# A change to a kernel

A Trainium2 kernel in raw Bass. Each change is traced through the code before it is run; then its result is given, and at the end why.

## The inputs

From the reference program:

~~~python
D_MODEL = 1024
BATCH = 1
SEQ = 256
DEPTH = 2
ROPE_THETA = 500000.0
NORM_EPS = 1e-6
QBLOCK = 128
N_BRANCH = 3
MLA_HEADS = 8
MLA_NOPE = 64
MLA_ROPE = 32
MLA_V = 64
MLA_Q_RANK = 384
MLA_KV_RANK = 256
HEAD_DIM = 64
PARTIAL_ROT_DIM = HEAD_DIM // 4
DIL_CONFIGS = ((128, 1), (512, 4), (2048, 16))
DIL_GROUPS = len(DIL_CONFIGS)
DIL_HEADS = 6
DIFF_HEADS = 4
D_FF = 2816
CONV_WIDTH = 3
GATE_COLS = N_BRANCH * D_MODEL
MLA_COLS = MLA_Q_RANK + MLA_KV_RANK + MLA_ROPE
DIL_COLS = DIL_GROUPS * 3 * DIL_HEADS * HEAD_DIM
DIFF_COLS = 3 * DIFF_HEADS * 2 * HEAD_DIM
IN_COLS = GATE_COLS + MLA_COLS + DIL_COLS + DIFF_COLS
SPLITS = [GATE_COLS, GATE_COLS + MLA_COLS, GATE_COLS + MLA_COLS + DIL_COLS]
MLA_OUT = MLA_HEADS * MLA_V
DIL_OUT = DIL_HEADS * HEAD_DIM
DIFF_OUT = DIFF_HEADS * 2 * HEAD_DIM
kernel_name = 'hybrid_mla_dilated_diff_encoder'
_drawn_inputs = setup_inputs
def setup_inputs(seed: int = 0) -> dict:
    key = jax.random.key(seed)
    ks = jax.random.split(key, 24)
    f32 = jnp.float32
    def nrm(k, shape, scale):
        return jax.random.normal(k, shape, f32) * scale
    def gain(k, n):
        return 1.0 + 0.02 * jax.random.normal(k, (DEPTH, n), f32)
    x = jax.random.normal(ks[0], (BATCH, SEQ, D_MODEL), f32)
    positions = jnp.arange(SEQ, dtype=jnp.int32)[None, :] + jax.random.randint(ks[1], (BATCH, 1), 0, 1024, dtype=jnp.int32)
    return {
        'x': x,
        'positions': positions,
        'attn_pre_norm': gain(ks[2], D_MODEL),
        'w_in': nrm(ks[3], (DEPTH, D_MODEL, IN_COLS), D_MODEL ** -0.5),
        'mla_q_norm': gain(ks[4], MLA_Q_RANK),
        'mla_w_uq': nrm(ks[5], (DEPTH, MLA_Q_RANK, MLA_HEADS * (MLA_NOPE + MLA_ROPE)), MLA_Q_RANK ** -0.5),
        'mla_kv_norm': gain(ks[6], MLA_KV_RANK),
        'mla_w_ukv': nrm(ks[7], (DEPTH, MLA_KV_RANK, MLA_HEADS * (MLA_NOPE + MLA_V)), MLA_KV_RANK ** -0.5),
        'diff_lambda': nrm(ks[8], (DEPTH, 4, HEAD_DIM), 0.1),
        'diff_subln': gain(ks[9], 2 * HEAD_DIM),
        'w_branch_mla': nrm(ks[10], (DEPTH, MLA_OUT, D_MODEL), MLA_OUT ** -0.5),
        'w_branch_dil': nrm(ks[11], (DEPTH, DIL_OUT, D_MODEL), DIL_OUT ** -0.5),
        'w_branch_diff': nrm(ks[12], (DEPTH, DIFF_OUT, D_MODEL), DIFF_OUT ** -0.5),
        'w_out': nrm(ks[13], (DEPTH, D_MODEL, D_MODEL), D_MODEL ** -0.5),
        'attn_post_norm': gain(ks[14], D_MODEL),
        'ffn_pre_norm': gain(ks[15], D_MODEL),
        'w_up': nrm(ks[16], (DEPTH, D_MODEL, 2 * D_FF), D_MODEL ** -0.5),
        'ffn_conv': nrm(ks[17], (DEPTH, CONV_WIDTH, 2 * D_FF), CONV_WIDTH ** -0.5),
        'w_down': nrm(ks[18], (DEPTH, D_FF, D_MODEL), D_FF ** -0.5),
        'ffn_post_norm': gain(ks[19], D_MODEL),
    }
def setup_inputs(seed=0):
    import zlib
    import numpy as np
    out = dict(_drawn_inputs(seed))
    spreads = {}
    factors = {'mla_q_norm': 8.0,
     'mla_kv_norm': 8.0,
     'ffn_post_norm': 3.623,
     'diff_lambda': 3.863,
     'diff_subln': 8.0}
    for name, (base, spread) in spreads.items():
        noise = np.random.default_rng([zlib.crc32(name.encode()), seed]).standard_normal(out[name].shape)
        drawn = base * np.exp(spread * noise) if base else spread * noise
        out[name] = __import__('jax').numpy.asarray(drawn.astype(out[name].dtype))
    for name, factor in factors.items():
        out[name] = (out[name] * factor).astype(out[name].dtype)
    return out
~~~

## The kernel

This version passes the check below. Parts that the changes do not touch are left out, as marked.

~~~python
from contextlib import ExitStack
import math
import numpy as np
import concourse.bass as bass
from concourse import mybir
F32 = mybir.dt.float32
F32R = mybir.dt.float32r
BF16 = mybir.dt.bfloat16
I32 = mybir.dt.int32
ALU = mybir.AluOpType
ACT = mybir.ActivationFunctionType
AX = mybir.AxisListType
P = 128
D = 1024
SEQ = 256
DEPTH = 2
NT = SEQ // P
KD = D // P
EPS = 1e-6
MLA_H, NOPE, ROPE, MLA_V = 8, 64, 32, 64
QK_M = NOPE + ROPE
# ... lines 22 to 25 left out
D_FF = 2816
# ... lines 27 to 30 left out
MLA_SCALE = float(QK_M) ** -0.5
SCALE = float(HD) ** -0.5
MASKED = -(2.0 ** 100)
# ... lines 34 to 43 stand in the diff
    for c in range(2):
        pieces += [("mla", c, k, 4, 336) for k in (0, 4)]
    pieces += [("diff", 0, k, 4, 512) for k in (0, 4)]
    pieces += [("diff", 1, 0, 4, 512), ("uq", 0, 0, 3, 384), ("diff", 1, 4, 4, 512), ("uq", 1, 0, 3, 384)]
    pieces += [("diff", 2, 0, 4, 512), ("ukv", 0, 0, 2, 512), ("diff", 2, 4, 4, 512), ("ukv", 1, 0, 2, 512)]
# ... lines 49 to 57 left out
    for u in range(NU + 1):
        if u < NU:
            pieces += [("up", 2 * u, 0, 8, 256), ("up", 2 * u + 1, 0, 8, 256)]
        if u > 0:
            pieces += [("down", u - 1, 0, 2, 1024)]
    return pieces
PIECES = plan_pieces()
NPIECE = len(PIECES)
# ... lines 66 to 72 stand in the diff
    if kind in ("uq", "ukv") or (k0 + nk == 8 and ((kind == "diff" and c < 2) or (kind == "dil" and c % 3 < 2))):
        return 2
# ... lines 75 to 78 left out
def plan_steps():
# ... lines 80 to 128 left out
    assert not waiting
    s.append(("tp", 26))
    w()
    s.append(("tp", 27))
    w()
    s.append(("pv", 10))
    while n < PIECES.index(("out", 0, 0, 4, 512)):
        w()
# ... lines 137 to 143 stand in the diff
    return s
STEPS = plan_steps()
# ... lines 146 to 152 left out
    for n, (kind, c, k0, nk, cols) in enumerate(PIECES):
# ... lines 154 to 162 left out
TILES, FIRST_TILE = plan_tiles()
NTILE = len(TILES)
assert NTILE % NB == 0
BY_DVE = ("bmla", "bdiff", "bdil", "out", "down")
GROUP_END = {}
# ... lines 168 to 172 left out
        GROUP_END[_m] = _n
NFULL = NTILE - len(GROUP_END)
def completing_piece(m):
    kind, c = TILES[m][0:2]
    return max(n for n, x in enumerate(PIECES) if x[0] == kind and (kind == "down" or x[1] == c))
DONE_ORDER = sorted(range(NTILE), key=lambda m: (completing_piece(m), m))
def full_count(m):
    return sum(1 for x in DONE_ORDER[:DONE_ORDER.index(m) + 1] if x not in GROUP_END)
def emptied(n):
    who = "dve" if TILES[n][0] in BY_DVE else "act"
    if TILES[n][0] in ("out", "down"):
# ... lines 184 to 189 stand in the diff
          if kind in ("uq", "ukv") or (kind == "diff" and c < 2) or (kind == "dil" and c % 3 < 2)]
STAGE_OF = {n: s for s, n in enumerate(STAGED)}
# ... lines 192 to 200 stand in the diff
    out, rest = [], 2 * math.pi
    for _ in range(3):
# ... lines 203 to 210 left out
def build_trunk(nc, a, out):
    with ExitStack() as ctx:
        def sb(name, shape, dt=F32, scope=ctx):
            return scope.enter_context(nc.sbuf_tensor(name, shape, dt))
        def sem(name):
            return ctx.enter_context(nc.semaphore(name))
        sb("pad_512", [P, 96])
# ... lines 218 to 226 stand in the diff
        cosT = sb("cosT", [P, NT, 16])
        sinT = sb("sinT", [P, NT, 16])
        par_all = sb("par_all", [P, DEPTH, NPAR])
# ... lines 230 to 237 left out
        roots = sb("roots", [P, 6])
        sb("pad_512_b", [P, 32])
        with ExitStack() as one:
# ... lines 241 to 244 left out
            mla_seq = sb("mla_seq", [P, NT, 704], scope=one)
# ... lines 246 to 255 left out
        with ExitStack() as two:
# ... lines 257 to 260 left out
            merged = sb("merged", [P, NT, D], scope=two)
            sb("pad_merged", [P, 256], scope=two)
            sb("pad_two", [P, NT * DIL_G * 384 + SRING * 512], scope=two)
            xn = sb("x_normed", [P, NT, D], scope=two)
# ... lines 265 to 286 left out
        bank = [ctx.enter_context(nc.psum_tensor(f"bank{i}", [P, 512], F32)) for i in range(8)]
# ... lines 288 to 300 left out
        rinv = small[:, 48:52]
        rstd_attn = small[:, 52:54]
# ... lines 303 to 309 stand in the diff
        turn_full, turn_hi, turn_emptied = sem("turn_full"), sem("turn_hi"), sem("turn_emptied")
        t_full, t_emptied = sem("t_full"), sem("t_emptied")
        score_full, max_done, exp_done, probs_ready = sem("score_full"), sem("max_done"), sem("exp_done"), sem("probs_ready")
        o_full, o_hi, o_emptied = sem("o_full"), sem("o_hi"), sem("o_emptied")
        diff_rows, diff_hi, diff_lo = sem("diff_rows"), sem("diff_hi"), sem("diff_lo")
        squares, rstd_done = sem("squares"), sem("rstd_done")
        ffn_squares, xn_done = sem("ffn_squares"), sem("xn_done")
        lat_squares, lat_normed = sem("lat_squares"), sem("lat_normed")
        attn_means, latent_means, latent_roots = sem("attn_means"), sem("latent_means"), sem("latent_roots")
        head_means, head_roots = sem("head_means"), sem("head_roots")
        means_ready, roots_ready = sem("means_ready"), sem("roots_ready")
        merged_ready = sem("merged_ready")
        post_squares, x_ready = sem("post_squares"), sem("x_ready")
        conv_mid, conv_done = sem("conv_mid"), sem("conv_done")
        gelu_done, g_ready, g_hi_done, g_lo_done = sem("gelu_done"), sem("g_ready"), sem("g_hi_done"), sem("g_lo_done")
        gain_landed = sem("gain_landed")
        x_landed = sem("x_landed")
        positions_landed, parameters_landed, par_turned = sem("positions_landed"), sem("parameters_landed"), sem("par_turned")
        attn_gain_landed = sem("attn_gain_landed")
        lambda_landed = sem("lambda_landed")
        ident_ready, distance_ready, class_ready, masks_ready = sem("ident_ready"), sem("distance_ready"), sem("class_ready"), sem("masks_ready")
# ... lines 331 to 339 left out
        def weight_source(l, kind, c, k0, nk, cols):
            if kind in ("mla", "diff", "dil", "gate"):
                c0 = {"mla": MLA0 + 336 * c, "diff": DIFF0 + 512 * c, "dil": DIL0 + 384 * c, "gate": 512 * c}[kind]
                src = a["w_in"]
            elif kind == "uq":
                src, c0 = a["mla_w_uq"], 384 * c
            elif kind == "ukv":
                src, c0 = a["mla_w_ukv"], 512 * c
            elif kind in ("bmla", "bdil", "bdiff"):
                src, c0 = a["w_branch_" + kind[1:]], 0
            elif kind == "out":
                src, c0 = a["w_out"], 512 * c
            elif kind == "up":
                src, c0 = a["w_up"], (c % 2) * D_FF + 256 * (c // 2)
            else:
# ... lines 355 to 363 stand in the diff
            return cols.rearrange("p (r j) -> p r j", r=4)
        def own_order2(cols):
            return cols.rearrange("p (c j r) -> p c r j", c=2, r=4)
        def by_class2(cols):
            return cols.rearrange("p (c r j) -> p c r j", c=2, r=4)
        def class_rows(dram):
            view = dram[0].rearrange("(j r) d -> r j d", r=4)
# ... lines 371 to 379 stand in the diff
                    s = slice(h * 512, h * 512 + 512)
                    part, t_of, dst = class_rows(out)[2 * t + r_odd]
                    eng.wait_ge(x_ready, X_START + 8 * DEPTH - 4 + 2 * t + h + 1)
                    eng.dma_start(dst[:, s], x[part, t_of, s]).then_inc(out_landed, 16)
        block = ctx.enter_context(nc.Block())
        @block.sync
        def _(sp):
            for t in range(NT):
                for h in range(2):
# ... lines 389 to 403 stand in the diff
        def _(pool):
            nc.gpsimd.memset(ident[:], 0.0)
# ... lines 406 to 432 left out
            def rope(view, heads, first, half, t):
                step = 16 // half
# ... lines 435 to 446 left out
            for l in range(DEPTH):
# ... lines 448 to 486 left out
                for j in range(6):
                    pool.wait_ge(means_ready, l * 6 + (j + 1))
                    nc.gpsimd.tensor_tensor(roots[:, j:j + 1], mean_squares[:, j:j + 1], minus_half[:], ALU.pow).then_inc(roots_ready, 1)
        @block.scalar
        def _(act):
            act.sem_inc(t_emptied, BASE)
# ... lines 493 to 501 left out
                nc.scalar.activation(cosT[:], turns[:], ACT.Sin).then_inc(tables, 1)
            def lambda_exps():
# ... lines 504 to 513 stand in the diff
                if n == 0:
                    act.wait_ge(rstd_done, l + 1)
                src = bank[n % NB]
                wait_tile(act, l, n)
                if n in STAGE_OF:
# ... lines 519 to 521 left out
                    dst = stage[:, s % SRING, :]
# ... lines 523 to 541 left out
            def empty_t(l, key):
# ... lines 543 to 546 left out
                if what == "tq":
                    kind, c, h, t = TILES[STAGED[i]]
                    rows = slice(t * P, (t + 1) * P)
                    if kind == "uq" or kind == "ukv":
                        dst = (mla_qT if kind == "uq" else mla_kT)[0:QK_M, 4 * c:4 * c + 4, rows]
                        nc.scalar.activation(dst, T_BANK[0:QK_M, :].rearrange("p (h q) -> p h q", h=4), ACT.Copy,
                                             scale=MLA_SCALE if kind == "uq" else 1.0).then_inc(t_emptied, 1)
                    elif kind == "diff":
                        dst = (diff_qT if c == 0 else diff_kT)[:, :, rows]
                        nc.scalar.activation(dst, T_BANK[:].rearrange("p (h q) -> p h q", h=4), ACT.Copy,
                                             scale=SCALE if c == 0 else 1.0).then_inc(t_emptied, 1)
                    else:
                        dst = (dil_qT if c % 3 == 0 else dil_kT)[:, :, c // 3, rows]
                        nc.scalar.activation(dst, T_BANK[:, 0:384].rearrange("p (h q) -> p h q", h=3), ACT.Copy,
                                             scale=SCALE if c % 3 == 0 else 1.0).then_inc(t_emptied, 1)
                elif what == "tp":
                    if i < 16:
                        g, qt, part = i // 2, i % 2, 0
                        freed = g - 4
                    else:
                        pair, qt, part = dil_place(i)
# ... lines 568 to 575 left out
                    else:
                        nc.scalar.activation(probsT[:, slot, :, qt * P:qt * P + P], T_BANK[:].rearrange("p (b q) -> p b q", b=4),
                                             ACT.Copy).then_inc(t_emptied, 1)
                else:
                    nc.scalar.activation(diff_o[:, i, :], T_BANK[:], ACT.Copy, scale=par_all[:, l, G_SUB:G_SUB + 1]).then_inc(t_emptied, 1)
                    act.wait_ge(t_emptied, BASE + l * NTB + (n + 1))
                    nc.scalar.activation(diff_oT[:, 0, :, i * P:i * P + P], diff_o[:, i, :].rearrange("p (h q) -> p h q", h=4),
                                         ACT.Copy).then_inc(diff_hi, 1)
            def empty_turn(l, what):
# ... lines 585 to 588 left out
                for b, (k0, nk) in enumerate(TURN_BANKS[what]):
# ... lines 590 to 592 left out
                    if what == "attn" and l == 0 and b == 3:
                        split_hi(l, 1)
                    act.wait_ge(turn_full, l * NTURN + (m + 1))
                    src = bank[4 + b]
                    if what == "merged":
# ... lines 598 to 610 stand in the diff
                act.wait_ge(x_ready, X_START + l * 8)
                for t in range(NT):
                    last = nc.scalar.activation(xn[:, t, :], x[:, t, :], ACT.Square, scale=1.0 / 32, accum_out=ss[:, 2 * t:2 * t + 1])
                last.then_inc(squares, 1)
            def post_square(l, which, t, h):
                wait_tile(act, l, post_tile(which, t, h))
                nc.scalar.activation(xn[:, t, h * 512:h * 512 + 512], bank[post_tile(which, t, h) % NB][:], ACT.Square, scale=1.0 / 32,
                                     accum_out=ss[:, 4 + 2 * t + h:5 + 2 * t + h]).then_inc(post_squares, 1)
            def pre_square(l, t):
                for h in range(2):
                    act.wait_ge(x_ready, l * 8 + (X_START + 2 * t + h + 1))
# ... lines 622 to 632 stand in the diff
                for step in STEPS:
                    what = step[0]
                    if what == "pre":
# ... lines 636 to 640 left out
                    elif what == "lambda":
                        act.dma_start(post_gain[:], a["attn_post_norm"][l, :].partition_broadcast(P)).then_inc(gain_landed, 16)
                        if l == 0:
# ... lines 644 to 659 stand in the diff
                                post_square(l, 1, t, h)
                    elif what == "latent":
# ... lines 662 to 687 left out
                    elif what == "pv":
                        g = step[1]
                        if g < 4 or g >= 8:
                            act.wait_ge(o_full, l * NPV + (g + 1))
                            if g < 4:
                                nc.scalar.activation(mla_oT[:, g, 0, :], O_BANK[:, 0:SEQ], ACT.Copy).then_inc(o_hi, 1)
                            else:
                                nc.scalar.activation(dil_oT[:, g - 8, 0, :], O_BANK[:, 0:SEQ], ACT.Copy).then_inc(o_hi, 1)
# ... lines 696 to 709 stand in the diff
                                ch = 22 * b + 2 * u + j
                                last = nc.scalar.activation(conv[:, u % 2, b, j * SEQ:(j + 1) * SEQ],
                                                            bank[4 + c % 4][:, j * SEQ:(j + 1) * SEQ], ACT.Copy,
                                                            scale=par_all[:, l, 44 + ch:45 + ch])
                            last.then_inc(conv_mid, 1)
                            if c % 2 == 1:
                                act.wait_ge(conv_done, BASE + l * 2 * NU + c)
# ... lines 717 to 723 stand in the diff
                            for m in range(f, f + tiles_of(n)):
                                empty_tile(l, m)
            store_rows(act, 1)
# ... lines 727 to 733 stand in the diff
            V.memset(table_seed[:], 0.0).then_inc(seeded, 1)
            inv = np.power(500000.0, -np.arange(0, ROPE, 2, dtype=np.float64) / ROPE).astype(np.float32)
# ... lines 736 to 738 left out
            V.tensor_copy(par_all[:, :, PRE_A:PRE_A + 8], bank[0][:, 0:16].rearrange("p (l c) -> p l c", l=DEPTH)).then_inc(par_ready, 1)
# ... lines 740 to 766 left out
            def other_classes():
# ... lines 768 to 772 left out
                V.tensor_scalar(other_class, other_class, 0.0, MASKED, ALU.is_gt, ALU.mult).then_inc(class_ready, 1)
# ... lines 774 to 785 left out
            def lambda_parameters():
                dve.wait_ge(lam_exps, 1)
                for l in range(DEPTH):
                    V.tensor_scalar(par_all[:, l, G_SUB:G_SUB + 1], par_all[:, l, G_SUB:G_SUB + 1], 1.0 - lambda_init(l), None, ALU.mult)
# ... lines 790 to 799 stand in the diff
                    if what == "attn" and l == 0 and b == 1:
                        split_lo(l, 0)
                    if what == "attn" and l == 0 and b == 3:
                        split_lo(l, 1)
                    dve.wait_ge(turn_hi, l * NTURN + (m + 1))
                    src = bank[4 + b]
                    if what == "merged":
                        last = V.scalar_tensor_tensor(out=hT_lo[:, k0:k0 + 2, :], in0=src[:].rearrange("p (k q) -> p k q", k=2), scalar=0.5,
# ... lines 808 to 821 stand in the diff
                    dve.wait_ge(t_full, l * NTB + (T_OF[("tp", 2 * p - 1)] + 1))
                    if p == 8:
# ... lines 824 to 890 left out
            def mean(key, first):
                V.tensor_scalar(mean_squares[:, ROOT[key]:ROOT[key] + 1], ss[:, first:first + 1], ss[:, first + 1:first + 2], EPS,
                                ALU.add, ALU.add).then_inc(means_ready, 1)
# ... lines 894 to 908 left out
            def empty_branch(l, n):
                kind = PIECES[n][0]
                f = first_of(n)
                for m in range(f, f + 4):
                    h, t = TILES[m][2:4]
                    s = slice(h * 512, h * 512 + 512)
                    g0 = {"bmla": 0, "bdil": D, "bdiff": 2 * D}[kind] + h * 512
# ... lines 916 to 927 left out
            for l in range(DEPTH):
                if l:
                    split_lo(l, 0)
                for step in STEPS:
# ... lines 932 to 941 left out
                    elif what == "lambda" and l == 0:
                        lambda_sums()
# ... lines 944 to 951 stand in the diff
                        for t in range(NT):
# ... lines 953 to 961 stand in the diff
                            if t == 0:
                                dve.wait_ge(gain_landed, (l * 2 + 2) * 16)
# ... lines 964 to 987 left out
                    elif what == "td":
                        t = step[1]
                        dve.wait_ge(diff_hi, l * 2 + (t + 1))
                        V.tensor_tensor(diff_oT[:, 1, :, t * P:t * P + P], diff_o[:, t, :].rearrange("p (h q) -> p h q", h=4),
                                        diff_oT[:, 0, :, t * P:t * P + P].bitcast(F32), ALU.subtract).then_inc(diff_lo, 1)
# ... lines 993 to 999 stand in the diff
                        elif kind == "out" and c == 0 and k0 == 4:
                            dve.wait_ge(gain_landed, (l * 2 + 1) * 16)
                            for t in range(NT):
                                post_gained(l, 0, t, 0)
                        elif kind == "up":
                            u, b = c // 2, c % 2
                            dve.wait_ge(conv_mid, l * 2 * NU + (c + 1))
                            for j in range(2):
                                ch = 22 * b + 2 * u + j
                                o = j * SEQ
                                cv, src = conv[:, u % 2, b, :], bank[4 + c % 4]
# ... lines 1011 to 1019 left out
                            if c % 2 == 1:
                                dve.drain()
                                dve.wait_ge(gelu_done, l * NU + (u + 1))
                                V.tensor_tensor(conv[:, u % 2, 1, :], conv[:, u % 2, 1, :], conv[:, u % 2, 0, :], ALU.mult).then_inc(g_ready, 1)
                                dve.wait_ge(g_hi_done, l * NU + (u + 1))
                                V.tensor_tensor(by_class2(g_lo[:, u % 2, :]), own_order2(conv[:, u % 2, 1, :]),
                                                by_class2(g_hi[:, u % 2, :].bitcast(F32)), ALU.subtract).then_inc(g_lo_done, 1)
# ... lines 1027 to 1033 stand in the diff
                    PE.transpose(into, ident[:], ident[:])
            keep_clock(WARM_UP, bank[7][:, 0:P])
# ... lines 1036 to 1052 left out
            def rows(hi, lo, k, t):
                return hi[:, k, t * P:(t + 1) * P], lo[:, k, t * P:(t + 1) * P]
            def lhs_of(kind, c, k, t):
# ... lines 1056 to 1065 left out
                if kind == "bdil":
                    return dil_oT[:, k, 0, t * P:(t + 1) * P], dil_oT[:, k, 1, t * P:(t + 1) * P]
# ... lines 1068 to 1080 stand in the diff
                    pe.wait_ge(hi_done, 1)
                    for kk, t in left[0:4]:
                        wait_turned(0, "mla", 0, kk)
# ... lines 1084 to 1095 stand in the diff
                    if (kk, t) == (7, 0):
                        last.then_inc(tile_full, 1)
                last.then_inc(piece_used, 1)
            def use_piece(l, n):
                if l == 0 and n < 2:
# ... lines 1101 to 1119 stand in the diff
                    last.then_inc(piece_used, 1)
                    return
                halves = 2 if cols == 1024 else 1
                width = cols // halves
# ... lines 1124 to 1130 left out
                if kind == "bmla" or kind == "bdil":
                    pe.wait_ge(o_emptied, BASE + l * NPV + (4 if kind == "bmla" else NPV))
                if kind == "bdiff":
                    pe.wait_ge(diff_lo, l * 2 + 2)
                for m in range(f, f + NT * halves):
                    h, t = TILES[m][2:4]
                    if start:
                        if m >= NB:
# ... lines 1139 to 1141 left out
                            else:
                                pe.wait_ge(tile_emptied_dve, BASE + l * N_DVE + count)
# ... lines 1144 to 1150 stand in the diff
                            if m == f:
                                wait_turned(l, kind, c, kk)
                            last = passes(bank[m % NB][:, 0:width], lhs_of(kind, c, kk, t),
                                          hi[:, k, h * 512:h * 512 + width], lo[:, k, h * 512:h * 512 + width],
                                          start and k == 0 and part == parts[0], stop and k == p_nk - 1 and part == n)
                        if m == f + NT * halves - 1:
                            last.then_inc(piece_used, 1)
                    if stop and m not in GROUP_END:
                        last.then_inc(tile_full, 1)
            def turn(l, what):
                before = TURN_BEFORE[what]
                if what == "attn":
                    pe.wait_ge(conv_done, BASE + l * 2 * NU)
                else:
                    pe.wait_ge(turn_emptied, l * NTURN + before)
# ... lines 1166 to 1168 left out
                if what == "merged":
                    pe.wait_ge(o_emptied, BASE + l * NPV + NPV)
                    pe.wait_ge(t_emptied, BASE + l * NTB + NTB)
# ... lines 1172 to 1176 left out
                for b, t in order:
                    k0, nk = banks[b]
                    h = b // 2
                    if b == 0 and what in WAITS and (l or what != "attn"):
                        keep_clock(WAITS[what][t], bank[7][:, 3 * P:4 * P])
                    if b % 2 == 0:
# ... lines 1183 to 1193 stand in the diff
                    if t == NT - 1:
# ... lines 1195 to 1200 stand in the diff
                if key == ("tq", 0):
                    pe.wait_ge(turn_emptied, l * NTURN + 7)
                return t_bank(n)
            def wait_heads(l, i):
# ... lines 1205 to 1211 left out
                pe.wait_ge(t_emptied, BASE + l * NTB + (last + 1))
            def scores(l, p):
# ... lines 1214 to 1235 left out
                else:
                    pair, qt = dil_place(2 * p)[0:2]
                    q = slice(qt * P, qt * P + P)
                    for g in range(DIL_G):
                        cols = slice(0, SEQ) if g == 0 else slice(P + g * P, 2 * P + g * P)
# ... lines 1241 to 1246 left out
            def products(l, g):
# ... lines 1248 to 1265 left out
                else:
                    pair = g - 8
# ... lines 1268 to 1280 left out
            for l in range(DEPTH):
                for step in STEPS:
                    what = step[0]
                    if what == "turn":
# ... lines 1285 to 1290 stand in the diff
                        scores(l, step[1])
                    elif what == "pv":
                        products(l, step[1])
                    elif what == "tq":
                        s = step[1]
                        T_BANK = wait_t(l, step)
# ... lines 1297 to 1306 left out
                    elif what == "tp":
                        i = step[1]
                        T_BANK = wait_t(l, step)
# ... lines 1310 to 1320 left out
ROOT = {key: j for j, key in enumerate(((0, 0), ("pre", 0), (0, 1), ("pre", 1), (1, 0), (1, 1)))}
def post_tile(which, t, h):
    return NTILE - 4 + 2 * t + h if which else NTILE - 8 + 2 * h + t
def first_of(n):
    kind, c = PIECES[n][0:2]
# ... lines 1326 to 1346 left out
~~~

## The check

Each version is built for the chip and then run in the instruction-level simulator with its race detector on. The run must end, and the outputs must be finite and agree with the reference within bounds. A version can fail by a data race, a semaphore race, a deadlock, NaN or inf, wrong values, a read of memory that it has not written, or a refusal by the build. The simulator fills memory that was never written with NaN and refuses most reads of bytes that still belong to an earlier tile.

## Change 1, to the kernel above

~~~diff
--- before.py
+++ after.py
@@ -34,10 +34,11 @@
 NB = 4
 X_START = 4
 BASE = 1
-WAITS = {"attn": (4, 14, 22), "ffn": (12, 24, 6)}
+WAITS = {"attn": (4, 14, 22)}
 WARM_UP = 12
 WARM_UP_LOAD = 14
-RING = 3
+HI_RING = 4
+LOW_RING = 5
 NU = D_FF // 256
 def plan_pieces():
     pieces = []
@@ -66,7 +67,6 @@
 OUT0 = PIECES.index(("out", 0, 0, 4, 512))
 UP0 = PIECES.index(("up", 0, 0, 8, 256))
 JOINED = [PIECES.index(("bdil", 0, 0, 2, 1024)), PIECES.index(("out", 1, 0, 4, 512))]
-assert NPIECE % RING == 0
 K_TOTAL = {"mla": 8, "diff": 8, "uq": 3, "ukv": 2, "dil": 8, "gate": 8, "bmla": 4, "bdiff": 4, "bdil": 3, "out": 8}
 def staged_by(n):
     kind, c, k0, nk, _ = PIECES[n]
@@ -137,7 +137,7 @@
     s.append(("turn", "merged"))
     for _ in range(4):
         w()
-    s += [("mid",), ("turn", "ffn")]
+    s.append(("mid",))
     while n < NPIECE:
         w()
     s.append(("end",))
@@ -184,6 +184,8 @@
         while n + 1 < NTILE and TILES[n + 1][0] == TILES[n][0]:
             n += 1
     return who, sum(1 for m in DONE_ORDER[:DONE_ORDER.index(n) + 1] if (TILES[m][0] in BY_DVE) == (who == "dve"))
+def emptied_by_dve(m):
+    return sum(1 for x in DONE_ORDER[:DONE_ORDER.index(m) + 1] if TILES[x][0] in BY_DVE)
 N_DVE = sum(1 for x in TILES if x[0] in BY_DVE)
 N_ACT = NTILE - N_DVE
 STAGED = [n for n, (kind, c, h, t) in ((n, TILES[n]) for n in DONE_ORDER)
@@ -192,9 +194,9 @@
 NSTAGE = len(STAGED)
 SRING = 4
 TURN_BANKS = {"attn": [(0, 2), (2, 2), (4, 2), (6, 2)], "merged": [(0, 2), (2, 2), (4, 2), (6, 2)],
-              "ffn": [(0, 2), (2, 2), (4, 2), (6, 2)], "latent": [(0, 2), (2, 2), (4, 1)]}
+              "latent": [(0, 2), (2, 2), (4, 1)]}
 TURN_BEFORE = {"attn": 0, "latent": 4, "merged": 7, "ffn": 11}
-NTURN = 15
+NTURN = 19
 NPAR = 3 * FT * 2 + 22 + 1
 PRE_A, PRE_F, G_Q, G_KV, G_SUB, LAM = 132, 140, 148, 151, 153, 154
 def pieces_2pi():
@@ -218,9 +220,10 @@
         x = sb("x_rows", [P, NT, D])
         hT_hi = sb("hT_hi", [P, KD, SEQ], F32R)
         hT_lo = sb("hT_lo", [P, KD, SEQ], F32R)
-        raw = sb("w_raw", [P, RING, 2048])
-        w_hi = sb("w_hi", [P, RING, 2048], F32R)
-        w_lo = sb("w_lo", [P, RING, 2048], F32R)
+        with ExitStack() as under:
+            raw = sb("w_raw", [P, LOW_RING, 2048], scope=under)
+        w_low = sb("w_low", [P, LOW_RING, 2048], F32R)
+        w_hi = sb("w_hi", [P, HI_RING, 2048], F32R)
         post_gain = sb("post_gain", [P, D])
         ident = sb("ident", [P, P])
         mask = sb("mask", [P, NT, 512], BF16)
@@ -303,7 +306,7 @@
         half_rstd = small[:, 54:56]
         distance = rope_a[:, 0:P].bitcast(I32)
         other_class = rope_b[:, 0:P]
-        raw_landed = [sem(f"raw_landed{i}") for i in range(RING)]
+        raw_landed = [sem(f"raw_landed{i}") for i in range(LOW_RING)]
         hi_done, lo_done, piece_used = sem("hi_done"), sem("lo_done"), sem("piece_used")
         tile_full, tile_emptied_act, tile_emptied_dve = sem("tile_full"), sem("tile_emptied_act"), sem("tile_emptied_dve")
         roped = sem("roped")
@@ -355,9 +358,12 @@
                 src, c0, k0 = a["w_down"], 0, 2 * c
             view = src.rearrange("l (k p) n -> l p k n", p=P)
             return view[l, :, k0:k0 + nk, c0:c0 + cols]
-        def cut(buf, n):
+        def flat(buf, l, n):
             nk, cols = PIECES[n][3:5]
-            return buf[:, n % RING, 0:nk * cols].rearrange("p (k n) -> p k n", k=nk)
+            ring = HI_RING if buf is w_hi else LOW_RING
+            return buf[:, (l * NPIECE + n) % ring, 0:nk * cols]
+        def cut(buf, l, n):
+            return flat(buf, l, n).rearrange("p (k n) -> p k n", k=PIECES[n][3])
         def own_order(cols):
             return cols.rearrange("p (j r) -> p r j", r=4)
         def by_class(cols):
@@ -371,9 +377,13 @@
             return [(slice(64 * (r % 2), 64 * (r % 2) + 64), r // 2, view[r]) for r in range(4)]
         def wait_tile(eng, l, m):
             if m in GROUP_END:
-                eng.wait_ge(piece_used, l * NPIECE + (RING + GROUP_END[m] + 1))
+                eng.wait_ge(piece_used, l * NPIECE + (HI_RING + GROUP_END[m] + 1))
             else:
                 eng.wait_ge(tile_full, l * NFULL + full_count(m))
+        def turned_bank(t, k):
+            return bank[(0 if t == 0 else 6) + k // 4][:, (k % 4) * P:(k % 4 + 1) * P]
+        def tile_tokens(cols, t):
+            return cols.rearrange("p (j r) -> p j r", r=4)[:, :, 2 * t:2 * t + 2]
         def store_rows(eng, r_odd):
             for t in range(NT):
                 for h in range(2):
@@ -389,15 +399,15 @@
                     sp.dma_start(x[64 * h:64 * h + 64, t, :], tokens[h, :, t, :]).then_inc(x_landed, 16)
             for l in range(DEPTH):
                 for n, piece in enumerate(PIECES):
-                    if l or n >= RING:
-                        sp.wait_ge(lo_done, l * NPIECE + (n + 1))
-                    if l == 0 and n == RING + 3:
+                    if l or n >= LOW_RING:
+                        sp.wait_ge(piece_used, l * NPIECE + (HI_RING + n + 1 - LOW_RING))
+                    if l == 0 and n == 6:
                         for gain in GAINS[1:]:
                             sp.dma_start(*gain_rows(*gain)).then_inc(parameters_landed, 16)
                         sp.dma_start(par_rows[:, 0:3 * DEPTH, :],
                                      a["ffn_conv"].rearrange("l t (c p) -> c (l t) p", p=P)).then_inc(parameters_landed, 16)
                     sp.sem_inc(slot_claimed, 1)
-                    sp.dma_start(cut(raw, n), weight_source(l, *piece)).then_inc(raw_landed[n % RING], 16)
+                    sp.dma_start(cut(raw, l, n), weight_source(l, *piece)).then_inc(raw_landed[(l * NPIECE + n) % LOW_RING], 16)
             store_rows(sp, 0)
             sp.wait_ge(out_landed, 16 * 4 * 2)
         @block.gpsimd
@@ -504,10 +514,10 @@
                 act.wait_ge(lam_sums, 1)
                 nc.scalar.activation(lam_exp[:], lam_sum[:], ACT.Exp).then_inc(lam_exps, 1)
             def split_hi(l, n):
-                nk, cols = PIECES[n][3:5]
-                act.wait_ge(raw_landed[n % RING], (l * (NPIECE // RING) + (n // RING + 1)) * 16)
+                g = l * NPIECE + n
+                act.wait_ge(raw_landed[g % LOW_RING], (g // LOW_RING + 1) * 16)
                 act.wait_ge(piece_used, l * NPIECE + (n + 1))
-                nc.scalar.activation(w_hi[:, n % RING, 0:nk * cols], raw[:, n % RING, 0:nk * cols], ACT.Copy).then_inc(hi_done, 1)
+                nc.scalar.activation(flat(w_hi, l, n), flat(raw, l, n), ACT.Copy).then_inc(hi_done, 1)
             def empty_tile(l, n):
                 kind, c, h, t = TILES[n]
                 rstd = rstd_attn[:, t:t + 1]
@@ -598,13 +608,18 @@
                         last = nc.scalar.activation(hT_hi[:, k0:k0 + 2, :], src[:].rearrange("p (k q) -> p k q", k=2), ACT.Copy, scale=0.5)
                     else:
                         dst = latT_hi if what == "latent" else hT_hi
-                        g0 = {"attn": PRE_A, "ffn": PRE_F, "latent": G_Q}[what]
+                        g0 = {"attn": PRE_A, "latent": G_Q}[what]
                         for k in range(nk):
-                            col, from_bank = dst[:, k0 + k, :], src[:, k * SEQ:(k + 1) * SEQ]
-                            if what == "ffn":
-                                col, from_bank = own_order(col), by_class(from_bank)
-                            last = nc.scalar.activation(col, from_bank, ACT.Copy,
+                            last = nc.scalar.activation(dst[:, k0 + k, :], src[:, k * SEQ:(k + 1) * SEQ], ACT.Copy,
                                                         scale=par_all[:, l, g0 + k0 + k:g0 + k0 + k + 1])
+                    last.then_inc(turn_hi, 1)
+            def ffn_hi(l, t, pairs):
+                for pair in pairs:
+                    m = TURN_BEFORE["ffn"] + 4 * t + pair
+                    act.wait_ge(turn_full, l * NTURN + (m + 1))
+                    for k in (2 * pair, 2 * pair + 1):
+                        last = nc.scalar.activation(tile_tokens(hT_hi[:, k, :], t), turned_bank(t, k).rearrange("p (h j) -> p j h", h=2), ACT.Copy,
+                                                    scale=par_all[:, l, PRE_F + k:PRE_F + k + 1])
                     last.then_inc(turn_hi, 1)
             def pre_attn(l):
                 act.wait_ge(x_landed, 16 * 4)
@@ -622,11 +637,6 @@
                     last = nc.scalar.activation(xn[:, t, h * 512:h * 512 + 512], x[:, t, h * 512:h * 512 + 512], ACT.Square, scale=1.0 / 32,
                                                 accum_out=ss[:, 2 * t + h:2 * t + h + 1])
                 last.then_inc(ffn_squares, 1)
-            def pre_scale(l, t):
-                act.wait_ge(roots_ready, l * 6 + (ROOT["pre", t] + 1))
-                for h in range(2):
-                    s = slice(h * 512, h * 512 + 512)
-                    nc.scalar.activation(xn[:, t, s], x[:, t, s], ACT.Copy, scale=roots[:, ROOT["pre", t]:ROOT["pre", t] + 1]).then_inc(xn_done, 1)
             for l in range(DEPTH):
                 if l:
                     split_hi(l, 0)
@@ -644,16 +654,14 @@
                             lambda_exps()
                     elif what == "turn":
                         empty_turn(l, step[1])
-                        if step[1] == "ffn":
-                            split_hi(l, UP0 + 1)
                     elif what == "mid":
                         post_square(l, 0, 0, 1)
                         pre_square(l, 0)
                         post_square(l, 0, 1, 1)
-                        pre_scale(l, 0)
+                        ffn_hi(l, 0, range(4))
                         pre_square(l, 1)
                         act.dma_start(post_gain[:], a["ffn_post_norm"][l, :].partition_broadcast(P)).then_inc(gain_landed, 16)
-                        pre_scale(l, 1)
+                        ffn_hi(l, 1, range(4))
                     elif what == "end":
                         for t in range(NT):
                             for h in range(2):
@@ -696,14 +704,14 @@
                     elif what == "w":
                         n = step[1]
                         kind, c, k0, nk, cols = PIECES[n]
-                        if n + 2 < NPIECE and n != UP0 - 1:
+                        if n + 2 < NPIECE:
                             split_hi(l, n + 2)
                         if kind == "out" and c == 0 and k0 == 4:
                             for t in range(NT):
                                 post_square(l, 0, t, 0)
                         if kind == "up":
                             u, b = c // 2, c % 2
-                            act.wait_ge(piece_used, l * NPIECE + (RING + n + 1))
+                            act.wait_ge(piece_used, l * NPIECE + (HI_RING + n + 1))
                             if u >= 2:
                                 act.wait_ge(g_lo_done, l * NU + (u - 1))
                             for j in range(2):
@@ -717,7 +725,7 @@
                                 nc.scalar.activation(conv[:, u % 2, 0, :], conv[:, u % 2, 0, :], ACT.Gelu_apprx_tanh).then_inc(gelu_done, 1)
                                 act.wait_ge(g_ready, l * NU + (u + 1))
                                 if u >= 2:
-                                    act.wait_ge(piece_used, l * NPIECE + (RING + PIECES.index(("down", u - 2, 0, 2, 1024)) + 1))
+                                    act.wait_ge(piece_used, l * NPIECE + (HI_RING + PIECES.index(("down", u - 2, 0, 2, 1024)) + 1))
                                 nc.scalar.activation(by_class2(g_hi[:, u % 2, :]), own_order2(conv[:, u % 2, 1, :]), ACT.Copy).then_inc(g_hi_done, 1)
                         elif kind != "down" and k0 + nk == K_TOTAL[kind] and kind not in BY_DVE:
                             f = first_of(n)
@@ -727,7 +735,6 @@
         @block.vector
         def _(dve):
             V = nc.vector
-            V.sem_inc(lo_done, RING)
             for started in (tile_emptied_dve, conv_done, o_emptied):
                 V.sem_inc(started, BASE)
             V.sem_inc(x_ready, X_START)
@@ -790,10 +797,8 @@
                     V.tensor_scalar(par_all[:, l, LAM:LAM + 1], lam_exp[:, l, 1:2], lam_exp[:, l, 0:1], -lambda_init(l), ALU.subtract, ALU.add)
                 dve.drain()
             def split_lo(l, n):
-                nk, cols = PIECES[n][3:5]
-                s = slice(0, nk * cols)
                 dve.wait_ge(hi_done, l * NPIECE + (n + 1))
-                V.tensor_tensor(w_lo[:, n % RING, s], raw[:, n % RING, s], w_hi[:, n % RING, s].bitcast(F32), ALU.subtract).then_inc(lo_done, 1)
+                V.tensor_tensor(flat(w_low, l, n), flat(raw, l, n), flat(w_hi, l, n).bitcast(F32), ALU.subtract).then_inc(lo_done, 1)
             def empty_turn(l, what):
                 for b, (k0, nk) in enumerate(TURN_BANKS[what]):
                     m = TURN_BEFORE[what] + b
@@ -808,14 +813,28 @@
                                                       in1=hT_hi[:, k0:k0 + 2, :].bitcast(F32), op0=ALU.mult, op1=ALU.subtract)
                     else:
                         hi, lo = (latT_hi, latT_lo) if what == "latent" else (hT_hi, hT_lo)
-                        g0 = {"attn": PRE_A, "ffn": PRE_F, "latent": G_Q}[what]
+                        g0 = {"attn": PRE_A, "latent": G_Q}[what]
                         for k in range(nk):
-                            lo_k, hi_k, from_bank = lo[:, k0 + k, :], hi[:, k0 + k, :].bitcast(F32), src[:, k * SEQ:(k + 1) * SEQ]
-                            if what == "ffn":
-                                lo_k, hi_k, from_bank = own_order(lo_k), own_order(hi_k), by_class(from_bank)
-                            last = V.scalar_tensor_tensor(out=lo_k, in0=from_bank, scalar=par_all[:, l, g0 + k0 + k:g0 + k0 + k + 1],
-                                                          in1=hi_k, op0=ALU.mult, op1=ALU.subtract)
+                            last = V.scalar_tensor_tensor(out=lo[:, k0 + k, :], in0=src[:, k * SEQ:(k + 1) * SEQ],
+                                                          scalar=par_all[:, l, g0 + k0 + k:g0 + k0 + k + 1],
+                                                          in1=hi[:, k0 + k, :].bitcast(F32), op0=ALU.mult, op1=ALU.subtract)
                     last.then_inc(turn_emptied, 1)
+            def ffn_lo(l, t, pairs):
+                for pair in pairs:
+                    m = TURN_BEFORE["ffn"] + 4 * t + pair
+                    dve.wait_ge(turn_hi, l * NTURN + (m + 1))
+                    for k in (2 * pair, 2 * pair + 1):
+                        last = V.scalar_tensor_tensor(out=tile_tokens(hT_lo[:, k, :], t), in0=turned_bank(t, k).rearrange("p (h j) -> p j h", h=2),
+                                                      scalar=par_all[:, l, PRE_F + k:PRE_F + k + 1],
+                                                      in1=tile_tokens(hT_hi[:, k, :], t).bitcast(F32), op0=ALU.mult, op1=ALU.subtract)
+                    last.then_inc(turn_emptied, 1)
+            def pre_scale(l, t):
+                dve.wait_ge(ffn_squares, l * NT + (t + 1))
+                mean(("pre", t), 2 * t)
+                dve.wait_ge(roots_ready, l * 6 + (ROOT["pre", t] + 1))
+                for h in range(2):
+                    s = slice(h * 512, h * 512 + 512)
+                    V.tensor_scalar(xn[:, t, s], x[:, t, s], roots[:, ROOT["pre", t]:ROOT["pre", t] + 1], None, ALU.mult).then_inc(xn_done, 1)
             def negmax_of(l, p):
                 if p >= 8:
                     dve.wait_ge(score_full, l * 28 + (2 * p + 2))
@@ -944,8 +963,6 @@
                         lambda_parameters()
                     elif what == "turn":
                         empty_turn(l, step[1])
-                        if step[1] == "ffn":
-                            split_lo(l, UP0 + 1)
                         if step[1] == "merged":
                             split_lo(l, OUT0 + 1)
                     elif what == "mid":
@@ -953,9 +970,13 @@
                             dve.wait_ge(post_squares, l * 8 + (t + 3))
                             mean((0, t), 4 + 2 * t)
                             post_gained(l, 0, t, 1)
+                            if t == 1:
+                                ffn_lo(l, 0, (0, 1))
                             post_add(l, 0, t)
-                            dve.wait_ge(ffn_squares, l * NT + (t + 1))
-                            mean(("pre", t), 2 * t)
+                            if t == 1:
+                                ffn_lo(l, 0, (2, 3))
+                            pre_scale(l, t)
+                        ffn_lo(l, 1, range(4))
                     elif what == "end":
                         for t in range(NT):
                             dve.drain()
@@ -993,7 +1014,7 @@
                     elif what == "w":
                         n = step[1]
                         kind, c, k0, nk, cols = PIECES[n]
-                        if n + 2 < NPIECE and n not in (OUT0 - 1, UP0 - 1):
+                        if n + 2 < NPIECE and n != OUT0 - 1:
                             split_lo(l, n + 2)
                         if kind in ("bmla", "bdiff", "bdil") and k0 + nk == K_TOTAL[kind]:
                             empty_branch(l, n)
@@ -1027,7 +1048,7 @@
         @block.tensor
         def _(pe):
             PE = nc.tensor
-            pe.sem_inc(piece_used, RING)
+            pe.sem_inc(piece_used, HI_RING)
             pe.wait_ge(ident_ready, 1)
             def keep_clock(steps, into):
                 for _ in range(steps):
@@ -1068,13 +1089,13 @@
                 u = c
                 return g_hi[:, u % 2, k * SEQ + t * P:k * SEQ + t * P + P], g_lo[:, u % 2, k * SEQ + t * P:k * SEQ + t * P + P]
             def wait_turned(l, kind, c, k):
-                what = {"mla": "attn", "uq": "latent", "ukv": "latent", "out": "merged", "up": "ffn"}.get(kind)
+                what = {"mla": "attn", "uq": "latent", "ukv": "latent", "out": "merged"}.get(kind)
                 if what is None or c != 0:
                     return
                 kk = k + 3 if kind == "ukv" else k
                 pe.wait_ge(turn_emptied, l * NTURN + (TURN_BEFORE[what] + kk // 2 + 1))
             def use_first(n):
-                hi, lo = cut(w_hi, n), cut(w_lo, n)
+                hi, lo = cut(w_hi, 0, n), cut(w_low, 0, n)
                 k0, cols = PIECES[n][2], PIECES[n][4]
                 left = [(k0 + k, t) for k in range(4) for t in range(NT)]
                 if n == 0:
@@ -1084,12 +1105,12 @@
                         a_hi, a_lo = rows(hT_hi, hT_lo, kk, t)
                         PE.matmul(bank[t][:, 0:cols], a_lo, hi[:, kk, :], start=kk == 0, stop=False)
                         PE.matmul(bank[t][:, 0:cols], a_hi, hi[:, kk, :], start=False, stop=False)
-                    pe.wait_ge(lo_done, 1 + RING)
+                    pe.wait_ge(lo_done, 1)
                     for kk, t in left[0:4]:
                         PE.matmul(bank[t][:, 0:cols], hT_hi[:, kk, t * P:(t + 1) * P], lo[:, kk, :], start=False, stop=False)
                     left = left[4:]
                 else:
-                    pe.wait_ge(lo_done, n + 1 + RING)
+                    pe.wait_ge(lo_done, n + 1)
                 for kk, t in left:
                     wait_turned(0, "mla", 0, kk)
                     last = passes(bank[t][:, 0:cols], rows(hT_hi, hT_lo, kk, t), hi[:, kk - k0, :], lo[:, kk - k0, :], False, kk == 7)
@@ -1101,19 +1122,17 @@
                     use_first(n)
                     return
                 kind, c, k0, nk, cols = PIECES[n]
-                if n in JOINED:
+                if n in JOINED or n in (UP0, UP0 + 1):
                     return
                 parts = [n - 1, n] if n - 1 in JOINED else [n]
-                hi, lo = cut(w_hi, n), cut(w_lo, n)
-                pe.wait_ge(lo_done, l * NPIECE + (n + 1 + RING))
+                hi, lo = cut(w_hi, l, n), cut(w_low, l, n)
+                pe.wait_ge(lo_done, l * NPIECE + (n + 1))
                 if kind == "up":
                     u, b = c // 2, c % 2
                     if c >= 4:
                         pe.wait_ge(conv_done, BASE + l * 2 * NU + (c - 3))
                     for j in range(2):
                         for k in range(8):
-                            if j == 0:
-                                wait_turned(l, kind, c, k)
                             last = passes(bank[4 + c % 4][:, j * SEQ:(j + 1) * SEQ],
                                           (hi[:, k, j * P:(j + 1) * P], lo[:, k, j * P:(j + 1) * P]),
                                           hT_hi[:, k, :], hT_lo[:, k, :], k == 0, k == 7)
@@ -1144,7 +1163,7 @@
                         else:
                             pe.wait_ge(tile_emptied_dve, BASE + l * N_DVE + 0)
                     for part in parts:
-                        hi, lo = cut(w_hi, part), cut(w_lo, part)
+                        hi, lo = cut(w_hi, l, part), cut(w_low, l, part)
                         p_k0, p_nk = PIECES[part][2:4]
                         for k in range(p_nk):
                             kk = k if kind == "down" else p_k0 + k
@@ -1183,11 +1202,9 @@
                         if what == "attn":
                             pe.wait_ge(x_landed, 16 * 4)
                             pe.wait_ge(x_ready, l * 8 + (2 * t + h + 1))
-                        elif what == "ffn":
-                            pe.wait_ge(xn_done, l * 4 + (2 * t + h + 1))
                         elif what == "merged":
                             pe.wait_ge(merged_ready, l * 4 + (2 * h + t + 1))
-                    rows = {"latent": mla_seq, "merged": merged, "attn": x, "ffn": xn}[what]
+                    rows = {"latent": mla_seq, "merged": merged, "attn": x}[what]
                     for k in range(nk):
                         last = PE.transpose(bank[4 + b][:, k * SEQ + t * P:k * SEQ + t * P + P],
                                             rows[:, t, (k0 + k) * P:(k0 + k + 1) * P], ident[:])
@@ -1195,6 +1212,40 @@
                         last.then_inc(turn_full, 1)
                 if what in WAITS and (l or what != "attn"):
                     keep_clock(WAITS[what][NT], bank[3][:, 0:P])
+            def turn_ffn(l, t):
+                if t == 0:
+                    pe.wait_ge(tile_emptied_dve, BASE + l * N_DVE + emptied_by_dve(post_tile(0, 1, 0)))
+                for k in range(KD):
+                    if k % 4 == 0:
+                        pe.wait_ge(xn_done, l * 4 + (2 * t + k // 4 + 1))
+                    last = PE.transpose(turned_bank(t, k), xn[:, t, k * P:(k + 1) * P], ident[:])
+                    if k % 2 == 1:
+                        last.then_inc(turn_full, 1)
+            def up_tile(l, c, j, t, ks):
+                n = UP0 + c
+                hi, lo = cut(w_hi, l, n), cut(w_low, l, n)
+                pe.wait_ge(lo_done, l * NPIECE + (n + 1))
+                for k in ks:
+                    if k % 2 == 0:
+                        pe.wait_ge(turn_emptied, l * NTURN + (TURN_BEFORE["ffn"] + 4 * t + k // 2 + 1))
+                    dst = tile_tokens(bank[4 + c][:, j * SEQ:(j + 1) * SEQ], t)
+                    a_hi, a_lo = tile_tokens(hT_hi[:, k, :], t), tile_tokens(hT_lo[:, k, :], t)
+                    w_of = slice(j * P, (j + 1) * P)
+                    PE.matmul(dst, lo[:, k, w_of], a_hi, start=k == 0, stop=False, skip_group_check=True)
+                    PE.matmul(dst, hi[:, k, w_of], a_lo, start=False, stop=False, skip_group_check=True)
+                    last = PE.matmul(dst, hi[:, k, w_of], a_hi, start=False, stop=k == 7, skip_group_check=True)
+                return last
+            def first_ups(l):
+                turn_ffn(l, 0)
+                for ks in (range(0, 4), range(4, 8)):
+                    for c in range(2):
+                        for j in range(2):
+                            up_tile(l, c, j, 0, ks)
+                turn_ffn(l, 1)
+                for c in range(2):
+                    for j in range(2):
+                        last = up_tile(l, c, j, 1, range(8))
+                    last.then_inc(piece_used, 1)
             def wait_t(l, key):
                 n = T_OF[key]
                 pe.wait_ge(t_emptied, BASE + l * NTB + (max(n - 1, 0) if n < N_EARLY else n))
@@ -1285,6 +1336,8 @@
                         turn(l, step[1])
                     elif what == "params" and l == 0:
                         turn_parameters()
+                    elif what == "mid":
+                        first_ups(l)
                     elif what == "w":
                         use_piece(l, step[1])
                     elif what == "score":
~~~

### Trace

1. The hunks, in order.
- Constants: `WAITS` loses "ffn"; `RING = 3` becomes `HI_RING = 4`, `LOW_RING = 5`; the ring assert goes.
- Steps: `("turn", "ffn")` is dropped.
- `emptied_by_dve` is new; `TURN_BANKS` loses "ffn"; `NTURN` 15 → 19.
- SBUF: `raw` has 5 slots in a closed scope, `w_low` 5 slots after it, `w_hi` 4 slots; five `raw_landed`.
- `flat`/`cut` index by g = `l * NPIECE + n`; `wait_tile` uses `HI_RING`; `turned_bank` (banks 0, 1 and 6, 7) and `tile_tokens` are new.
- SP waits on `piece_used` in place of `lo_done`.
- ACT: `split_hi` by g; `ffn_hi` new; `pre_scale` removed; split of `UP0 + 1` moves to step `UP0 - 1`.
- DVE: seed of `lo_done` removed; `split_lo` writes `w_low`; `ffn_lo`, `pre_scale` new.
- PE: `piece_used` seeded 4; `lo_done` waits lose the offset; `turn_ffn`, `first_ups` new, and `up_tile` new, on banks 4, 5.

2. Space. Before: 3 + 3 + 3 slots of 8192 bytes. After: `w_low` is allocated once `raw`'s scope has closed, giving 5 + 4 slots of 8192 bytes. Both come to 73728 bytes per partition.

3. Rings. After PE finishes piece m, `piece_used` is 4 + m + 1.
- SP, piece g, waits for `HI_RING + n + 1 - LOW_RING`, that is g, reached when piece g − 5 is used. At g = 5: value 5, piece 0, slot 0. Correct owner.
- ACT waits for `piece_used >= g + 1`, piece g − 4. At g = 4: value 5, piece 0, `w_hi` slot 0.
- `raw_landed[g % 5]` at `(g // 5 + 1) * 16`: g = 7 gives slot 2, value 32, the second DMA there. One DMA per semaphore is in flight.
- DVE writes `w_low` over `raw` only after `hi_done >= g + 1`, so ACT's read of `raw` is complete. PE reads `w_low` under its own name after `lo_done >= g + 1`, which fits the unseeded count.
- `first_ups` increments `piece_used` once per c, standing in for the skipped `UP0`, `UP0 + 1`.
The rings hold.

4. Can the earlier split block? At step `UP0 - 1` ACT splits `UP0 + 1`. It needs piece `UP0 - 3` used, and the DMA needs `UP0 - 4` used. Both are "out" pieces that PE runs before "mid". No cycle arises here.

5. The "mid" chain and its counts.
- DVE t = 0: `mean((0,0))`, `post_add`, then `pre_scale` waits for `ffn_squares` 1 from `pre_square(l, 0)`; `xn_done` reaches 2.
- PE `turn_ffn(l, 0)` raises `turn_full` to 12..15; ACT `ffn_hi(l, 0)` raises `turn_hi` to 12..15.
- DVE t = 1: `ffn_lo` pairs 0, 1; `post_add`; pairs 2, 3; `pre_scale(l, 1)` waits for `ffn_squares` 2, which ACT gives after `ffn_hi(l, 0)` and `x_ready`.
- PE `turn_ffn(l, 1)` gives 16..19. Per layer 11 + 8 = 19 = `NTURN`.
- The means keep the order (0,0), ("pre",0), (0,1), ("pre",1) of `ROOT`.
Every wait has a producer that does not depend on it. The bodies of `post_gained` and `post_add` are left out.

6. Entry into the banks. `post_tile(0, t, h)` gives banks 0, 1 for h = 0, since `NTILE % NB == 0`. `turn_ffn` waits for `tile_emptied_dve` up to `post_tile(0, 1, 0)`. ACT's `post_square` reads of those banks precede `post_squares >= 3`, which DVE passes before `xn_done`. Banks 6, 7 are reused by c = 2, 3 only after `up_tile` has waited for `turn_emptied` 19 at t = 1, k = 6. Entry and reuse are ordered.

7. Sharing inside a bank. `turned_bank(0, k)`: k = 0, 1 are bank 0 columns 0:256, k = 2, 3 bank 0 columns 256:512, all 128 partitions. PE does `if k % 2 == 1: last.then_inc(turn_full, 1)`. ACT pair 0 waits for `turn_full >= 12` and reads k = 0, 1. Is PE out of bank 0 by then? Between k = 1 and k = 2 PE has no wait, because `xn_done` is waited on only at `k % 4 == 0`. The transposes k = 2, 3 complete at value 13, which pair 0 does not wait for. So a TensorE write and a ScalarE read of bank 0 are unordered. The same holds for k = 4, 5 against 6, 7 in bank 1, and for banks 6, 7.
The Trainium skill, "PSUM — Partial Sum Buffer", states that two engines on one bank and quadrant collide even at disjoint columns, read against read included, and that guards go by bank, not by address. The removed "ffn" turn signalled one bank per `turn_full`, at `t == NT - 1`; that wait went with it. This is a bank conflict, first at l = 0, t = 0.

8. A second pair. DVE `ffn_lo(l, 1, range(4))` pair 0 waits for `turn_hi >= 16` and reads bank 6, k = 0, 1. ACT goes on to pair 1, bank 6, k = 2, 3, with only `turn_full >= 17` before it. Nothing from DVE holds ACT back, so ScalarE and VectorE read bank 6 unordered.

9. Accumulation in `first_ups`, t = 0, bank 4 (c = 0).
- ks 0..3, j = 0: `start=k == 0` opens the group on columns 0:256, `r` 0:2.
- ks 0..3, j = 1: `start=True` again in bank 4. By the same page, a first matmul clears the written-bits of the whole bank.
- ks 4..7, j = 0: k = 4 has `start=False` and finds the bits clear, so it overwrites; k = 0..3 are lost.
- j = 1 keeps its bits and sums all eight.
Bank 5 behaves alike. For t = 1 each group runs k = 0..7 unbroken, and clearing bits leaves the t = 0 data alone. So 128 gate and 128 value channels carry half their sum for half the tokens: finite, wrong, on every schedule. The fault is expected at run time, not at build.

10. Operands and first reads. `V.tensor_scalar` on `xn`, `x`, `roots` is all SBUF; it follows ACT's write of `xn[:, t]` through `ffn_squares`. `ffn_lo` has one PSUM input. Shapes are [128, 64, 2] on each side. `hT_hi` is overwritten by `ffn_hi` after `post_square(l, 0, 1, 1)` has waited for the last "out" tile, so PE's reads of the merged rows are done. The two t halves cover all 256 columns before c = 2 reads them.

11. Weighing. Rings, counts and space close. Two faults stand: the missing order on the banks (steps 7, 8) and the lost partial sums (step 9). The missing order exists on every schedule and is met in `turn_ffn(0, 0)`, before any `up_tile` matmul and long before outputs are compared. The forecast is a failure by a PSUM bank conflict between the transposes k = 2, 3 and `ffn_hi` pair 0 in bank 0; should that pass unflagged, wrong values follow from step 9.

Verdict before the run: it fails with a data race (chance of passing: 4 in 100).

### Result

The version failed with a data race.

~~~text
PsumBankConflict: PSUM bank conflict (core 0): Activation READ(bank0) and the earlier PE WRITE(bank0) both use PSUM bank 0, partitions 0-31, and nothing orders them: the earlier instruction is PE instruction #1654 and engine Activation is only synchronized with PE instructions through #1652.
Prior Instruction I-6274 :  PE Matmult out=[dt.float32@bank0_set+384:[[512, 128], [1, 128]]] in=[dt.float32@ident_set:[[128, 128], [1, 128]], dt.float32@x_normed_set+384:[[2048, 128], [1, 128]]] start_tensor_calc=True stop_tensor_calc=True is_transpose=True tile_size=(128, 128) tile_position=(0, 0)  update:S[turn_full]++1
Current Instruction I-1613 : ACT Activation wait:S[turn_full]>=12 out=[dt.float32r@hT_hi_set:[[2048, 128], [4, 64], [1, 2]]] in=[dt.float32@bank0_set:[[512, 128], [1, 64], [64, 2]], 0, dt.float32@par_all_set+140:[[310, 128], [1, 1]], 0] func=ActivationFunctionType.Copy 
~~~

## Trying a fix

Step 7 found it: I-1613 reads `bank0` at `turn_full>=12`, ordered through PE #1652 (k = 1), while PE #1654 writes `bank0_set+384` (k = 3). Waits must cover whole banks, for VectorE too (step 8); step 9's `first_ups` groups must not be open together in one bank.

~~~diff
--- before.py
+++ after.py
@@ -617,5 +617,5 @@
                 for pair in pairs:
                     m = TURN_BEFORE["ffn"] + 4 * t + pair
-                    act.wait_ge(turn_full, l * NTURN + (m + 1))
+                    act.wait_ge(turn_full, l * NTURN + (m + 2 - pair % 2))
                     for k in (2 * pair, 2 * pair + 1):
                         last = nc.scalar.activation(tile_tokens(hT_hi[:, k, :], t), turned_bank(t, k).rearrange("p (h j) -> p j h", h=2), ACT.Copy,
@@ -823,5 +823,5 @@
                 for pair in pairs:
                     m = TURN_BEFORE["ffn"] + 4 * t + pair
-                    dve.wait_ge(turn_hi, l * NTURN + (m + 1))
+                    dve.wait_ge(turn_hi, l * NTURN + (m + 2 - pair % 2))
                     for k in (2 * pair, 2 * pair + 1):
                         last = V.scalar_tensor_tensor(out=tile_tokens(hT_lo[:, k, :], t), in0=turned_bank(t, k).rearrange("p (h j) -> p j h", h=2),
@@ -1238,7 +1238,7 @@
             def first_ups(l):
                 turn_ffn(l, 0)
-                for ks in (range(0, 4), range(4, 8)):
-                    for c in range(2):
-                        for j in range(2):
+                for j in range(2):
+                    for ks in (range(0, 4), range(4, 8)):
+                        for c in range(2):
                             up_tile(l, c, j, 0, ks)
                 turn_ffn(l, 1)
~~~

At t = 0 both pairs of bank 0 now wait for 13 and those of bank 1 for 15, so PE leaves a bank before ScalarE reads it, and ScalarE before VectorE. These counts need no later VectorE work, so no cycle appears. In `first_ups`, j = 0 completes k = 0..7 in banks 4 and 5 before j = 1 starts. No total changes. The main risk is a fault past "mid", in code the failing run never reached. Chance of passing: 85 in 100.

The patched version passed the check.

The run confirms the patched version in the simulator; it was not run on a chip. The patch cures the fault: bank-wide waits order TensorE, ScalarE and VectorE. It gives up the overlap between pairs of one bank, and j = 1 at t = 0 now follows all of j = 0, so its k = 0..3 no longer precede the waits for pairs 2 and 3. The reordered loop was not tested alone, so step 9's fault is not proven by a run.

## Why change 1 failed

The rule that decides the case is in the message and in the Trainium skill, "PSUM — Partial Sum Buffer": two engines on one bank and quadrant must be ordered, even at disjoint columns. The page reports error 1004 and wrong reads when they overlap, so a chip is exposed too. Before the change, each `turn_full` of the "ffn" turn covered one whole bank, at `t == NT - 1`.

The trace in hindsight. Step 7 decided it, and the message confirms its bank, wait value, reader and writer. Step 8's ScalarE and VectorE pair on bank 6 and step 9's lost partial sums were not reached by the failing run; the patched version removes both along with the first fault, so its pass tests neither alone. Steps 2 and 3 assumed that the builder places `w_low` on the bytes of `raw`; the patched version keeps those lines, which supports the rings in the simulator alone. Step 5 rested on the left-out bodies of `post_gained` and `post_add`, and step 7's account of the old turn on the left-out `order`.

To carry over. When a change makes TensorE signal a PSUM reader in finer steps, check that the count the reader waits for covers every write into that bank and quadrant that is not itself ordered after the read, not just the columns read. Two engines that read one bank and quadrant need an order between them too. When matmul groups are interleaved, check that no second `start=True` lands in a bank and quadrant where an earlier group still has matmuls to add.
